# A change to a kernel

A Trainium2 kernel in Tile for eight cores. Each change is traced through the code before it is run; then its result is given, and at the end why.

## The inputs

From the reference program:

~~~python
D_MODEL = 1024
BATCH = 1
SEQ = 1024
DEPTH = 1
N_HEADS = 8
QK_NOPE_DIM = 64
QK_ROPE_DIM = 32
QK_DIM = QK_NOPE_DIM + QK_ROPE_DIM
V_DIM = 64
Q_LORA = 256
KV_LORA = 256
ROPE_THETA = 10000.0
Q_BLOCK = 128
F_GROUPS = 4
F_GROUP_DIM = 128
F_DIM = F_GROUPS * F_GROUP_DIM
N_BRANCH = 2
IN_DIM = Q_LORA + KV_LORA + QK_ROPE_DIM + F_DIM + N_BRANCH * D_MODEL
SPLITS = (Q_LORA, Q_LORA + KV_LORA, Q_LORA + KV_LORA + QK_ROPE_DIM, Q_LORA + KV_LORA + QK_ROPE_DIM + F_DIM)
PEER_HEADS = 8
PEER_NKEYS = 128
PEER_EXPERTS = PEER_NKEYS * PEER_NKEYS
PEER_QDIM = 256
PEER_HALF = PEER_QDIM // 2
PEER_TOPK = 16
PEER_CHUNK = 128
DN_ALPHA = (2.0 * DEPTH) ** 0.25
DN_BETA = (8.0 * DEPTH) ** -0.25
LN_EPS = 1e-5
RMS_EPS = 1e-6
kernel_name = "hybrid_mla_fnet_peer_deepnorm_encoder"
_drawn_inputs = setup_float32
def setup_float32(seed: int = 0) -> dict:
    key = jax.random.key(0)
    ks = jax.random.split(key, 24)
    f32 = jnp.float32
    def nrm(k, shape, scale):
        return jax.random.normal(k, shape, f32) * scale
    L = DEPTH
    return {
        'x': nrm(ks[0], (BATCH, SEQ, D_MODEL), 1.0),
        'ln0_g': 1.0 + nrm(ks[1], (D_MODEL,), 0.02),
        'ln0_b': nrm(ks[2], (D_MODEL,), 0.02),
        'w_in': nrm(ks[3], (L, D_MODEL, IN_DIM), D_MODEL ** -0.5),
        'b_in': nrm(ks[4], (L, IN_DIM), 0.02),
        'q_norm_g': 1.0 + nrm(ks[5], (L, Q_LORA), 0.02),
        'kv_norm_g': 1.0 + nrm(ks[6], (L, KV_LORA), 0.02),
        'w_uq': nrm(ks[7], (L, Q_LORA, N_HEADS * QK_DIM), Q_LORA ** -0.5),
        'w_uk': nrm(ks[8], (L, KV_LORA, N_HEADS * QK_NOPE_DIM), KV_LORA ** -0.5),
        'w_uv': nrm(ks[9], (L, KV_LORA, N_HEADS * V_DIM), DN_BETA * KV_LORA ** -0.5),
        'w_o_attn': nrm(ks[10], (L, N_HEADS * V_DIM, D_MODEL), (N_HEADS * V_DIM) ** -0.5),
        'w_fourier': nrm(ks[11], (L, F_DIM, D_MODEL), DN_BETA * F_DIM ** -0.5),
        'w_out': nrm(ks[12], (L, D_MODEL, D_MODEL), DN_BETA * D_MODEL ** -0.5),
        'b_out': nrm(ks[13], (L, D_MODEL), 0.02),
        'ln1_g': 1.0 + nrm(ks[14], (L, D_MODEL), 0.02),
        'ln1_b': nrm(ks[15], (L, D_MODEL), 0.02),
        'peer_w_q': nrm(ks[16], (L, D_MODEL, PEER_HEADS * PEER_QDIM), D_MODEL ** -0.5),
        'peer_keys': nrm(ks[17], (L, PEER_HEADS, 2, PEER_NKEYS, PEER_HALF), PEER_HALF ** -0.5),
        'peer_w_u': nrm(ks[18], (L, PEER_EXPERTS, D_MODEL), D_MODEL ** -0.5),
        'peer_w_v': nrm(ks[19], (L, PEER_EXPERTS, D_MODEL), DN_BETA),
        'ln2_g': 1.0 + nrm(ks[20], (L, D_MODEL), 0.02),
        'ln2_b': nrm(ks[21], (L, D_MODEL), 0.02),
    }
def setup_float32(seed=0):
    import zlib
    import numpy as np
    out = dict(_drawn_inputs(seed))
    spreads = {}
    factors = {'b_in': 3.416, 'q_norm_g': 8.0, 'kv_norm_g': 8.0, 'ln2_g': 2.958, 'ln2_b': 2.748}
    for name, (base, spread) in spreads.items():
        noise = np.random.default_rng([zlib.crc32(name.encode()), seed]).standard_normal(out[name].shape)
        drawn = base * np.exp(spread * noise) if base else spread * noise
        out[name] = __import__('jax').numpy.asarray(drawn.astype(out[name].dtype))
    for name, factor in factors.items():
        out[name] = (out[name] * factor).astype(out[name].dtype)
    return out
def setup_inputs():
    return {k: jnp.asarray(v).astype(jnp.bfloat16) for k, v in setup_float32(0).items()}
~~~

## The kernel

This version passes the check below. Parts that the changes do not touch are left out, as marked.

~~~python
import math
import ml_dtypes
import numpy as np
import concourse.bass as bass
import concourse.tile as tile
from concourse import mybir
from concourse.kernels.custom_comms.mesh import (
    tile_mesh_allgather_device,
    tile_mesh_alltoall_device,
    tile_mesh_reducescatter_device,
)
BF = mybir.dt.bfloat16
F32 = mybir.dt.float32
HF = mybir.dt.float16
I32 = mybir.dt.int32
# ... lines 16 to 18 left out
GROUPS = [list(range(8))]
WORLD = ("core_a", "core_b", "hbm")
ALPHA = 2.0 ** 0.25
LN_EPS = 1e-5
RMS_EPS = 1e-6
PAIRS = [(i, j) for i in range(16) for j in range(16) if (i + 1) * (j + 1) <= 16]
NC_ = len(PAIRS)
# ... lines 26 to 33 stand in the diff
def _tables():
    s = np.arange(1024)
    out = np.zeros((8, 128, 8, 2, 128), np.float32)
# ... lines 37 to 52 left out
    identb = np.eye(128).astype(ml_dtypes.bfloat16)
# ... lines 54 to 57 left out
    ints = np.zeros((128, 128 + NC_), np.int32)
    ints[:, :128] = np.arange(128)
    ints[:, 128:] = [i * 16 + j for i, j in PAIRS]
    return dft_s, small, identb, rope, ints
def kernel(tc, ins, outs):
# ... lines 63 to 70 left out
    t_ints = nc.inline_tensor(ints, name="tab_ints")
    pid = nc.sync.partition_id()
    V, S, G, T = nc.vector, nc.scalar, nc.gpsimd, nc.tensor
    def rowb(name):
        ap = ins[name]
        ap = ap[0, :] if len(ap.shape) == 2 else ap[:]
        return ap.partition_broadcast(128)
    def after(dma, first):
        tc.add_manual_dep(dma.ins, first.ins.name,
                          mybir.DependencyInfo(mybir.DependencyClass.Sync, mybir.DependencyReason.DATA), reason="issue order")
    with (
        tc.sbuf_pool(name="per", bufs=1) as per,
        tc.psum_pool(name="ps", bufs=1) as psp,
    ):
        def one(name):
            return psp.tile([128, 512], F32, name=name, tag="one", bufs=8)
        def oneh(name, dt=HF):
            return psp.tile([128, 1024], dt, name=name, tag="one", bufs=8)
        early_cm = tc.sbuf_pool(name="early", bufs=1)
        early = early_cm.__enter__()
        x_sb = early.tile([128, 1024], BF, name="x_sb", tag="x_sb")
        nc.sync.dma_start(x_sb[:], ins["x"][0, :, :])
        rows = early.tile([1, 2, 1024], BF, name="rows")
        nc.sync.dma_start(rows[:, 0, :], ins["ln0_g"][:].unsqueeze(0))
        nc.sync.dma_start(rows[:, 1, :], ins["ln0_b"][:].unsqueeze(0))
        rows2 = early.tile([1, 3, 1024], BF, name="rows2")
        b_in = early.tile([1, 3104], BF, name="b_in")
        qrow = early.tile([1, 512], BF, name="qrow")
        def row(dst, name):
            ap = ins[name]
            nc.scalar.dma_start(dst, ap[:, :] if len(ap.shape) == 2 else ap[:].unsqueeze(0))
# ... lines 102 to 104 left out
        w_in = ins["w_in"][0].rearrange("(k p) c -> p k c", p=128)
        csm = per.tile([128, 7, 128], HF, name="csm")
        nc.sync.dma_start(csm[:], t_small[:, :].rearrange("p (a b) -> p a b", a=7))
        ident = csm[:, 0, :]
        wa = early.tile([128, 8, 1056], BF, name="wa", tag="RA", bufs=1)
        nc.sync.dma_start(wa[:, :, 256:544], w_in[:, :, 256:544])
        rp = early.tile([128, 64], F32, name="rp")
        nc.sync.dma_start(rp[:], t_rope[bass.ds(pid * 128, 128), :])
        nc.sync.dma_start(wa[:, :, 0:256], w_in[:, :, 0:256])
        w_uk = early.tile([128, 2, 512], BF, name="w_uk")
        nc.sync.dma_start(w_uk[:], ins["w_uk"][0].rearrange("(k p) c -> p k c", p=128))
        w_uv = early.tile([128, 2, 512], BF, name="w_uv")
        nc.sync.dma_start(w_uv[:], ins["w_uv"][0].rearrange("(k p) c -> p k c", p=128))
# ... lines 118 to 125 stand in the diff
        row(rows2[:, 1, :], "ln1_b")
        row(rows2[:, 2, :], "b_out")
        zt = early.tile([128, 512], HF, name="zt")
        V.memset(zt[:], 0.0)
        ones_row = per.tile([1, 128], BF, name="ones_row")
        V.memset(ones_row[:], 1.0)
        twos_row = per.tile([1, 128], BF, name="twos_row")
        V.memset(twos_row[:], 2.0)
        neghalf = per.tile([128, 1], F32, name="neghalf")
        V.memset(neghalf[:], -0.5)
        epst = per.tile([128, 1], F32, name="epst")
# ... lines 137 to 142 left out
        def rstd_of(pool, var_ap, eps, name, mul=None):
            t1 = pool.tile([128, 1], F32, name=name + "_v", bufs=1)
            if mul is None:
                V.tensor_scalar(t1[:], var_ap, eps, None, ALU.add)
            else:
                V.tensor_scalar(t1[:], var_ap, mul, eps, ALU.mult, ALU.add)
            t2 = pool.tile([128, 1], F32, name=name + "_r", bufs=1)
            G.tensor_tensor(t2[:], t1[:], neghalf[:], ALU.pow)
            return t2
        def norm_stats(pool, src, name, p=slice(0, 128)):
# ... lines 153 to 158 left out
        def warm_up(n):
            w = one("warm")
            for _ in range(n):
# ... lines 162 to 173 stand in the diff
        h_b = early.tile([128, 1024], HF, name="h_b", tag="h_b")
        hT = early.tile([128, 8, 128], HF, name="hT", tag="hT")
        for n in range(2):
            sl = slice(n * 512, (n + 1) * 512)
            V.scalar_tensor_tensor(t0[:, sl], x_sb[:, sl], mv0[:, 0:1], gb0[0][n][:], ALU.subtract, ALU.mult)
        for n in range(2):
            sl = slice(n * 512, (n + 1) * 512)
            V.scalar_tensor_tensor(h_b[:, sl], t0[:, sl], rs0[:], gb0[1][n][:], ALU.mult, ALU.add)
            pt = oneh("hT_ps")
            for k in range(4):
                T.transpose(pt[:, k * 128:(k + 1) * 128], h_b[:, n * 512 + k * 128:n * 512 + (k + 1) * 128], ident)
            (V.tensor_copy if n else S.copy)(hT[:, 4 * n:4 * n + 4].rearrange("p a b -> p (a b)"), pt[:, 0:512])
            if n == 0:
                warm_up(1)
        def proj(ps, w, c0, n, b0_):
            T.matmul(ps, ones_row[:], b_in[:, b0_:b0_ + n], start=True, stop=False)
# ... lines 190 to 196 stand in the diff
        T.matmul(p_qg[:], ones_row[:], qrow[:], start=True, stop=True)
        qg = early.tile([128, 512], BF, name="qg")
        ss = early.tile([128, 2], F32, name="ss")
        sq = early.tile([128, 256], F32, name="sq", bufs=2)
        S.activation(sq[:], p_kv[:, 0:256], ACT.Square, accum_out=ss[:, 1:2])
        S.copy(qg[:], p_qg[:])
# ... lines 203 to 205 left out
        kb = early.tile([128, 32], F32, name="kb")
        V.tensor_tensor(ka[:], kr[:], rp[:, 0:32], ALU.mult)
        V.tensor_tensor(kb[:, 0:16], kr[:, 16:32], rp[:, 32:48], ALU.mult)
        rkv = rstd_of(early, ss[:, 1:2], RMS_EPS, "rkv", mul=1.0 / 256)
        V.tensor_tensor(kb[:, 16:32], kr[:, 0:16], rp[:, 48:64], ALU.mult)
        V.tensor_tensor(krp[:, 64:96], ka[:], kb[:], ALU.add)
        p_cq = one("p_cq")
        proj(p_cq[:, 0:256], wa, 0, 256, 0)
        cn = early.tile([128, 512], HF, name="cn")
        V.scalar_tensor_tensor(cn[:, 256:512], p_kv[:, 0:256], rkv[:], qg[:, 256:512], ALU.mult, ALU.mult)
        ptk_ = oneh("krT_ps")
        T.transpose(ptk_[:, 0:128], krp[:], ident)
        S.copy(send_k[64:128], ptk_[64:128, 0:128].unsqueeze(1).broadcast_to([64, 8, 128]))
        sq2 = early.tile([128, 256], F32, name="sq", bufs=2)
        S.activation(sq2[:], p_cq[:, 0:256], ACT.Square, accum_out=ss[:, 0:1])
        warm_up(1)
        pt = oneh("cT_ps")
        T.transpose(pt[:, 0:128], cn[:, 256:384], ident)
        T.transpose(pt[:, 128:256], cn[:, 384:512], ident)
# ... lines 225 to 228 left out
        for i in range(2):
            pk = one("pk")
# ... lines 231 to 236 left out
            else:
                S.copy(send_k[0:64, 0:4, :].rearrange("p a b -> p (a b)"), pk[0:64, :])
        tile_mesh_allgather_device(tc, KT[0:97], send_k[0:97].rearrange("p a b -> p (a b)"), "R p f -> S p R f", replica_groups=GROUPS)
        pv = one("pv")
        for k in range(2):
            T.matmul(pv[:], cT[:, k, :], w_uv[:, k, :], start=(k == 0), stop=(k == 1))
        V.scalar_tensor_tensor(cn[:, 0:256], p_cq[:, 0:256], rq[:], qg[:, 0:256], ALU.mult, ALU.mult)
        S.copy(send_v[:, :, 0:64], pv[:].rearrange("p (h v) -> p h v", h=8))
        ptc = oneh("ptc")
        T.transpose(ptc[:, 0:128], cn[:, 0:128], ident)
        T.transpose(ptc[:, 128:256], cn[:, 128:256], ident)
        cqT = early.tile([128, 2, 128], HF, name="cqT")
        V.tensor_copy(cqT[:].rearrange("p a b -> p (a b)"), ptc[:, 0:256])
        warm_up(2)
        qs = early.tile([128, 8, 96], F32, name="qs", tag="f4", bufs=2)
        qsf = qs[:].rearrange("p a b -> p (a b)")
        for n0, n in ((0, 512), (512, 256)):
            p_q = one("p_q")
# ... lines 255 to 261 stand in the diff
        S.copy(zs[:], p_z[:])
        VZ = early.tile([128, 8448], HF, name="VZ", tag="RA", bufs=1)
        Vt = VZ[:, 0:4160].rearrange("p (r f) -> p r f", r=8)
        evz = VZ[:, 4160:8256].rearrange("p (r f) -> p r f", r=8)
        tile_mesh_allgather_device(tc, Vt, send_v[:].rearrange("p a b -> p (a b)"), "R p f -> S p R f", replica_groups=GROUPS)
        tile_mesh_allgather_device(tc, evz, zs[:], "R p f -> S p R f", replica_groups=GROUPS)
# ... lines 268 to 271 left out
        V.tensor_tensor(q1[:], qs[:, :, 64:96], rp[:, 0:32].unsqueeze(1).broadcast_to([128, 8, 32]), ALU.mult)
        V.tensor_tensor(q2[:, :, 0:16], qs[:, :, 80:96], rp[:, 32:48].unsqueeze(1).broadcast_to([128, 8, 16]), ALU.mult)
        V.tensor_tensor(q2[:, :, 16:32], qs[:, :, 64:80], rp[:, 48:64].unsqueeze(1).broadcast_to([128, 8, 16]), ALU.mult)
        V.tensor_tensor(qa[:, :, 64:96], q1[:], q2[:], ALU.add)
        QT = early.tile([97, 8, 128], HF, name="QT")
        ptq = oneh("ptq")
        for h in range(8):
            T.transpose(ptq[0:96, h * 128:(h + 1) * 128], qa[:, h, 0:96], ident)
        V.tensor_copy(QT[0:96].rearrange("p a b -> p (a b)"), ptq[0:96, :])
        QT2 = early.tile([97, 8, 128], HF, name="QT2", tag="x_sb")
        oT_in = early.tile([128, 8, 64], HF, name="oT_in")
        mx = early.tile([128, 8, 2], F32, name="mx")
        dft = early.tile([128, 8, 256], HF, name="dft", tag="dft")
        gt = early.tile([128, 2048], HF, name="gt")
        def pass_a(h):
            first = None
            for n in range(2):
                pa = one("pa")
                mm = T.matmul(pa[:], QT[0:96, h, :], KT[0:96, 4 * n:4 * n + 4, h * 128:(h + 1) * 128], start=True, stop=True)
                first = first or mm
# ... lines 292 to 294 left out
        def turn_q(h):
            ptq2 = oneh("ptq2")
            T.transpose(ptq2[0:97, 0:128], qa[:, h, :], ident)
            S.copy(QT2[:, h, :], ptq2[0:97, 0:128])
        PTs = {}
        def pass_b(h):
            PT = early.tile([128, 1024], HF, name="PT", tag="PT", bufs=3)
            PTs[h] = PT
            for n in range(2):
                pb = one("pb")
                for r in range(4):
                    T.matmul(pb[:, r * 128:(r + 1) * 128], KT[0:97, 4 * n + r, h * 128:(h + 1) * 128], QT2[:, h, :], start=True, stop=True)
                S.activation(PT[:, n * 512:(n + 1) * 512], pb[:], ACT.Exp)
        def values(h):
            for r in range(8):
# ... lines 310 to 316 stand in the diff
        for i, dst in ((0, g1), (1, b1)):
            for n in range(2):
                pgb = one("pgb")
                T.matmul(pgb[:], ones_row[:], rows2[:, i, n * 512:(n + 1) * 512], start=True, stop=True)
                S.copy(dst[:, n * 512:(n + 1) * 512], pgb[:])
        def gate_steps(n, cuts):
# ... lines 323 to 329 stand in the diff
            yield
        firsts = [pass_a(0), pass_a(1)]
        steps = gate_steps(2, (1, 3, 5))
        next(steps)
        turn_q(0)
        firsts.append(pass_a(2))
        next(steps)
        turn_q(1)
        pos = [one("po0"), None]
        rc = early.tile([128, 2, 4], F32, name="rc")
        oT = early.tile([128, 4, 128], HF, name="oT")
        def finish_o(i):
            po4 = pos[i][:, 0:260].rearrange("p (h v) -> p h v", h=4)
            V.reciprocal(rc[:, i, :].unsqueeze(2), po4[:, :, 64:65])
            V.tensor_tensor(oT_in[:, 4 * i:4 * i + 4, :], po4[:, :, 0:64], rc[:, i, :].unsqueeze(2).broadcast_to([128, 4, 64]), ALU.mult)
        def turn_o(i):
            pto = oneh("pto")
            of = oT_in[:, 4 * i:4 * i + 4, :].rearrange("p h v -> p (h v)")
            for k in range(2):
                T.transpose(pto[:, k * 128:(k + 1) * 128], of[:, k * 128:(k + 1) * 128], ident)
# ... lines 350 to 355 stand in the diff
                firsts.append(pass_a(h + 3))
# ... lines 357 to 371 stand in the diff
                finish_o(0)
                pos[1] = one("po1")
            if h + 2 < 8:
# ... lines 375 to 383 left out
        for g in range(4):
            pu = one("pu")
            for s in range(8):
                T.matmul(pu[:, 0:256], evz[:, s, g * 128:(g + 1) * 128], dft[:, s, :], start=(s == 0), stop=(s == 7))
# ... lines 388 to 391 left out
        yT = early.tile([128, 4, 128], HF, name="yT")
        py = one("py")
        for g in range(4):
            T.matmul(py[:, g * 128:(g + 1) * 128], csm[:, 1, :], UV[:, g, 0, :], start=True, stop=False)
# ... lines 396 to 421 stand in the diff
        def turn_m(n):
            ptm = oneh("ptm")
            for k in range(4):
                T.transpose(ptm[:, k * 128:(k + 1) * 128], mb[:, n * 512 + k * 128:n * 512 + (k + 1) * 128], ident)
# ... lines 426 to 432 stand in the diff
        mix(0, 0)
        turn_m(1)
        mix(1, 0)
        r1 = early.tile([128, 1024], F32, name="r1", tag="f4", bufs=2)
        st1 = early.tile([128, 2, 6], F32, name="st1")
        for n in range(2):
            sl = slice(n * 512, (n + 1) * 512)
# ... lines 440 to 513 stand in the diff
                expert_a(i // 2, i % 2)
        sv = late.tile([128, 8, 2, 16], F32, name="sv")
        for hc in range(16):
            h, c = divmod(hc, 2)
            V.max(sv[:, h, c, 0:8], sp[:, hc, :])
# ... lines 519 to 524 stand in the diff
        for j in range(2):
            V.tensor_copy(si2[:, :, :, :, j], si_i[:].rearrange("p (h c i) -> p c h i", h=8, c=2))
        cand = late.tile([128, 8, NC_], F32, name="cand")
        o = 0
        for i0, i1 in ((0, 1), (1, 2), (2, 3), (3, 4), (4, 5), (5, 8), (8, 16)):
            n, w = i1 - i0, 16 // (i0 + 1)
            V.tensor_tensor(cand[:, :, o:o + n * w].rearrange("p h (a b) -> p h a b", a=n),
                            sv[:, :, 0, i0:i1].unsqueeze(3).broadcast_to([128, 8, n, w]),
                            sv[:, :, 1, 0:w].unsqueeze(2).broadcast_to([128, 8, n, w]), ALU.add)
            o += n * w
        V.scalar_tensor_tensor(cand[:].bitcast(I32), cand[:].bitcast(I32), -256,
                               cint[:, 128:].unsqueeze(1).broadcast_to([128, 8, NC_]), ALU.bitwise_and, ALU.bitwise_or)
        cv = late.tile([128, 8, 16], F32, name="cv")
        for h in range(8):
            V.max(cv[:, h, 0:8], cand[:, h, :])
# ... lines 540 to 548 stand in the diff
        cvi = cv[:].bitcast(I32)
        V.tensor_scalar(ij[:, 0], cvi, 4, 15, ALU.logical_shift_right, ALU.bitwise_and)
# ... lines 551 to 557 stand in the diff
            V.tensor_tensor(eq[:], ijf[:, c].unsqueeze(2).broadcast_to([128, 8, 16, 16]), io16, ALU.is_equal)
            e4 = eq[:].rearrange("p h i k -> p (h i) k").rearrange("p m (k j) -> p m k j", j=2)
# ... lines 560 to 580 stand in the diff
        grt = []
        iota2 = csm[:, 5:7, :].rearrange("p a b -> p (a b)").rearrange("p (b j) -> p b j", j=2).unsqueeze(1).broadcast_to([128, 4, 128, 2])
        LR = {}
        def hot(c, t0):
            return rT[:, c, t0:t0 + 8].rearrange("p (t j) -> p t j", j=2).unsqueeze(2).broadcast_to([128, 4, 128, 2])
        def onehots(v):
            L = late.tile([128, 4, 128, 2], HF, name="L", tag="L", bufs=2)
            R = late.tile([128, 4, 128, 2], HF, name="R", tag="R", bufs=2)
            V.tensor_tensor(L[:], iota2, hot(1, v * 8), ALU.is_equal)
            V.tensor_tensor(R[:], iota2, hot(0, v * 8), ALU.is_equal)
            V.tensor_tensor(R[:], R[:], hot(2, v * 8), ALU.mult)
            LR[v] = (L, R)
        def gate_group(u):
            q, uu = divmod(u, 4)
            if uu == 0:
                gsl.append(late.tile([128, 8, 16, 16], BF, name="gs", tag="gs", bufs=2))
            L, R = LR[u // 2]
            pgm = one("pgm")
            for i in range(4):
                tp, j = divmod((u % 2) * 4 + i, 2)
                T.matmul(pgm[:, i * 128:(i + 1) * 128], L[:, tp, :, j], R[:, tp, :, j], start=True, stop=True)
            gs = gsl[q]
            S.copy(gs[:].rearrange("p r a t -> p (r a) t")[:, :, uu * 4:(uu + 1) * 4], pgm[:].rearrange("p (t a) -> p a t", t=4))
            if uu == 3:
                if q % 4 == 0:
                    grt.append(late.tile([128, 4, 8, 16, 16], BF, name=f"gr{q // 4}", tag=f"gr{q // 4}"))
# ... lines 607 to 650 stand in the diff
            rs2 = late.tile([128, 1], F32, name=f"rs2{i}")
# ... lines 652 to 658 stand in the diff
            rq = late.tile([128, 256], F32, name="rq")
            V.scalar_tensor_tensor(rq[:], h1q[:], ALPHA, ysq[:], ALU.mult, ALU.add)
# ... lines 661 to 664 left out
            V.scalar_tensor_tensor(mq[:, 1:2], mq[:, 0:1], mq[:, 0:1], mq[:, 1:2], ALU.mult, ALU.add)
            pm = one("pm")
# ... lines 667 to 671 left out
            V.scalar_tensor_tensor(nv[:], ms[:, 0:1], ms[:, 0:1], ms[:, 1:2], ALU.mult, ALU.subtract)
            sq_ = late.tile([128, 1], F32, name="sq_")
            S.activation(sq_[:], nv[:], ACT.Sqrt, bias=epst[:], scale=-1.0)
            V.scalar_tensor_tensor(tq[:], rq[:], ms[:, 0:1], gbq[:, 0, :], ALU.subtract, ALU.mult)
            rr = late.tile([128, 1], F32, name="rr")
            V.reciprocal(rr[:], sq_[:])
            oq = late.tile([128, 256], BF, name="oq")
            V.scalar_tensor_tensor(oq[:], tq[:], rr[:], gbq[:, 1, :], ALU.mult, ALU.add)
            oallq = late.tile([128, 8, 256], BF, name="oallq", tag="gr1")
            tile_mesh_allgather_device(tc, oallq[:], oq[:], "R p f -> S p R f", replica_groups=GROUPS)
            for q in range(2):
                (nc.scalar if q else nc.sync).dma_start(out[0].rearrange("(r p) (q f) -> p q r f", p=128, q=4)[96 + 16 * q:112 + 16 * q], oallq[64 * q:64 * q + 64])
# ... lines 684 to 704 stand in the diff
                V.tensor_copy(ysrc[:, 768:1024], yy[1][:, 256:512])
            if p < 6:
                tile_mesh_reducescatter_device(tc, ysum[p // 4][16 * p:16 * p + 16, :], ysrc[:], "R (S p) f -> S p f", replica_groups=GROUPS)
            else:
                tile_mesh_reducescatter_device(tc, ysq[64 * (p - 6):64 * (p - 6) + 64, :], ysrc[:], "R (S p) (q f) -> S (p q) f", {"q": 4}, replica_groups=GROUPS)
# ... lines 710 to 714 left out
        late_order.__exit__(None, None, None)
        late_cm.__exit__(None, None, None)
~~~

## The check

Each version is built for the chip and then run in the instruction-level simulator with its race detector on. The run must end, and the outputs must be finite and agree with the reference within bounds. A version can fail by a data race, a semaphore race, a deadlock, NaN or inf, wrong values, a read of memory that it has not written, or a refusal by the build. The simulator fills memory that was never written with NaN and refuses most reads of bytes that still belong to an earlier tile. Tile gives a tile its slot at its first write; tiles of one tag take their slots in the order in which the code first writes them, while other ready work may be reordered; a deadlock over slots is found when the kernel is built.

## Change 1, to the kernel above

~~~diff
--- before.py
+++ after.py
@@ -26,8 +26,6 @@
 def input_shard_spec():
     return {
         "x": (None, WORLD, None),
-        "peer_w_q": (None, None, WORLD),
-        "peer_keys": (None, WORLD, None, None, None),
         "peer_w_u": (None, WORLD, None),
         "peer_w_v": (None, WORLD, None),
     }
@@ -118,8 +116,8 @@
         w_uq = early.tile([128, 2, 768], BF, name="w_uq")
         nc.sync.dma_start(w_uq[:], ins["w_uq"][0].rearrange("(k p) c -> p k c", p=128))
         nc.sync.dma_start(wa[:, :, 544:1056], w_in[:, :, 544:1056])
-        wg = per.tile([128, 8, 2048], BF, name="wg", tag="W1")
-        nc.sync.dma_start(wg[:, 0:4, 1024:1536], w_in[:, 0:4, 2080:2592])
+        wg = {n: per.tile([128, 8, 512], BF, name=f"wg{n}", tag=f"W1{n}") for n in (2, 3, 0, 1)}
+        nc.sync.dma_start(wg[2][:, 0:4, :], w_in[:, 0:4, 2080:2592])
         identb = per.tile([128, 128], BF, name="identb")
         nc.scalar.dma_start(identb[:], t_identb[:, :])
         row(rows2[:, 0, :], "ln1_g")
@@ -162,12 +160,16 @@
                 T.matmul(w[:], zt[:, 0:128], zt[:], start=True, stop=True)
         order_cm = tc.manual_schedule(engines={mybir.EngineType.PE, mybir.EngineType.DVE, mybir.EngineType.Activation})
         order_cm.__enter__()
+        gb0 = [[one(f"gb0{i}{n}") for n in range(2)] for i in range(2)]
+        def spread_row(i, n):
+            T.matmul(gb0[i][n][:], ones_row[:], rows[:, i, n * 512:(n + 1) * 512], start=True, stop=True)
         warm_up(6)
-        gb0 = [[one(f"gb0{i}{n}") for n in range(2)] for i in range(2)]
-        for i in range(2):
-            for n in range(2):
-                T.matmul(gb0[i][n][:], ones_row[:], rows[:, i, n * 512:(n + 1) * 512], start=True, stop=True)
-        warm_up(2)
+        spread_row(0, 0)
+        warm_up(3)
+        spread_row(0, 1)
+        spread_row(1, 0)
+        spread_row(1, 1)
+        warm_up(3)
         mv0 = norm_stats(early, x_sb, "ln0")
         rs0 = rstd_of(early, mv0[:, 1:2], LN_EPS, "ln0")
         t0 = early.tile([128, 1024], F32, name="t0", tag="f4", bufs=2)
@@ -190,7 +192,7 @@
             for k in range(8):
                 T.matmul(ps, hT[:, k, :], w[:, k, c0:c0 + n], start=False, stop=(k == 7))
         send_k = early.tile([128, 8, 128], HF, name="send_k")
-        KT = early.tile([128, 8, 1024], HF, name="KT")
+        KT = early.tile([128, 8, 1024], HF, name="KT", tag="RB")
         p_kv = one("p_kv")
         proj(p_kv[:, 0:288], wa, 256, 288, 256)
         p_qg = one("p_qg")
@@ -255,7 +257,7 @@
             for k in range(2):
                 T.matmul(p_q[:, 0:n], cqT[:, k, :], w_uq[:, k, n0:n0 + n], start=(k == 0), stop=(k == 1))
             qcopy = S.activation(qsf[:, n0:n0 + n], p_q[:, 0:n], ACT.Copy, scale=96.0 ** -0.5)
-        after(nc.sync.dma_start(wg[:, 4:8, 1024:1536], w_in[:, 4:8, 2080:2592]), qcopy)
+        after(nc.sync.dma_start(wg[2][:, 4:8, :], w_in[:, 4:8, 2080:2592]), qcopy)
         p_z = one("p_z")
         proj(p_z[:], wa, 544, 512, 544)
         zs = early.tile([128, 512], HF, name="zs")
@@ -310,7 +312,7 @@
                 T.matmul(pos[h // 4][:, (h % 4) * 65:(h % 4) * 65 + 65], PTs[h][:, r * 128:(r + 1) * 128], Vt[:, r, h * 65:(h + 1) * 65], start=(r == 0), stop=(r == 7))
         def gate(n):
             pg = one("pg")
-            proj(pg[:], wg, n * 512, 512, 1056 + n * 512)
+            proj(pg[:], wg[n], 0, 512, 1056 + n * 512)
             S.activation(gt[:, n * 512:(n + 1) * 512], pg[:], ACT.Tanh, scale=0.5)
         g1 = early.tile([128, 1024], BF, name="g1", tag="g01")
         b1 = early.tile([128, 1024], BF, name="b1", tag="b01")
@@ -323,7 +325,7 @@
             pg = one("pg")
             T.matmul(pg[:], ones_row[:], b_in[:, 1056 + n * 512:1568 + n * 512], start=True, stop=False)
             for k in range(8):
-                T.matmul(pg[:], hT[:, k, :], wg[:, k, n * 512:(n + 1) * 512], start=False, stop=(k == 7))
+                T.matmul(pg[:], hT[:, k, :], wg[n][:, k, :], start=False, stop=(k == 7))
                 if k in cuts:
                     yield
             S.activation(gt[:, n * 512:(n + 1) * 512], pg[:], ACT.Tanh, scale=0.5)
@@ -350,6 +352,7 @@
             V.tensor_copy(oT[:, 2 * i:2 * i + 2].rearrange("p a b -> p (a b)"), pto[:, 0:256])
         def load(dst, src, h):
             after(nc.sync.dma_start(dst, src), firsts[h])
+        wo = []
         for h in range(8):
             pass_b(h)
             if h + 3 < 8:
@@ -357,15 +360,12 @@
             if h == 0:
                 load(dft[:], t_dft[bass.ds(pid * 128, 128), :].rearrange("p (a b) -> p a b", a=8), 0)
                 for n in (3, 0, 1):
-                    load(wg[:, :, n * 512:(n + 1) * 512], w_in[:, :, 1056 + n * 512:1568 + n * 512], 3)
-                wo = per.tile([128, 16, 1024], BF, name="wo", tag="W2")
-                load(wo[:, 4:8, :], ins["w_fourier"][0].rearrange("(k p) c -> p k c", p=128), 3)
-                load(wo[:, 0:4, :], ins["w_o_attn"][0].rearrange("(k p) c -> p k c", p=128), 3)
-                load(wo[:, 8:16, :], ins["w_out"][0].rearrange("(k p) c -> p k c", p=128), 3)
-                keys = early.tile([128, 2, 128], BF, name="keys")
-                load(keys[:], ins["peer_keys"][0, 0].rearrange("c n k -> n c k"), 3)
-                wq = per.tile([128, 8, 256], BF, name="wq")
-                load(wq[:], ins["peer_w_q"][0].rearrange("(k p) c -> p k c", p=128), 3)
+                    load(wg[n][:], w_in[:, :, 1056 + n * 512:1568 + n * 512], 3)
+                for i, (name, r0) in enumerate((("w_fourier", 0), ("w_o_attn", 0), ("w_out", 0), ("w_out", 512))):
+                    wo.append(per.tile([128, 4, 1024], BF, name=f"wo{i}", tag=f"W2{i}"))
+                    load(wo[i][:], ins[name][0, r0:r0 + 512, :].rearrange("(k p) c -> p k c", p=128), 3)
+                keys = early.tile([128, 16, 128], BF, name="keys", tag="dft")
+                nc.sync.dma_start(keys[:], ins["peer_keys"][0].rearrange("h c n k -> n (h c) k"))
             if h:
                 values(h - 1)
             if h == 4:
@@ -396,26 +396,32 @@
             T.matmul(py[:, g * 128:(g + 1) * 128], csm[:, 2, :], UV[:, g, 1, :], start=False, stop=True)
         V.tensor_copy(yT[:].rearrange("p a b -> p (a b)"), py[:])
         gate(1)
-        wu = ins["peer_w_u"][0].rearrange("(a b) d -> b a d", b=128)
-        wraw = per.tile([128, 16, 1024], BF, name="wraw", tag="W1")
-        for a in (0, 4, 8, 12):
-            nc.sync.dma_start(wraw[:, a:a + 4, :], wu[:, a:a + 4, :])
+        wqd = ins["peer_w_q"][0].rearrange("(j k d) c -> j d k c", j=4, k=8)
+        wq = [early.tile([128, 4, 2048], BF, name=f"wq{i}", tag=tag) for i, tag in enumerate(("RB", "RA"))]
+        for i in range(2):
+            for k in range(0, 4, 2):
+                nc.sync.dma_start(wq[i][:, k:k + 2, :], wqd[:, :, 4 * i + k:4 * i + k + 2, :])
+        wud = ins["peer_w_u"][0].rearrange("(m e) (j d) -> j e m d", e=32, j=4)
+        wraw = [per.tile([128, 4, 4, 256], BF, name=f"wraw{i}", tag=f"W1{n}") for i, n in enumerate((2, 3, 0, 1))]
+        def load_wu(a):
+            return nc.sync.dma_start(wraw[a // 4][:, a % 4:a % 4 + 2].rearrange("p a i d -> p (a i) d"), wud[:, :, 4 * a:4 * a + 8, :])
+        load_wu(0)
         ha = early.tile([128, 1024], F32, name="ha")
         S.activation(ha[:], h_b[:], ACT.Copy, scale=ALPHA)
         m1 = early.tile([128, 1024], F32, name="m1", tag="f4", bufs=2)
         m2 = early.tile([128, 1024], F32, name="m2", tag="f4", bufs=2)
         mb = early.tile([128, 1024], HF, name="mb", tag="mb")
         mT = early.tile([128, 8, 128], HF, name="mT", tag="hT")
-        keysT = per.tile([128, 2, 128], BF, name="keysT")
+        keysT = early.tile([128, 16, 128], BF, name="keysT")
         for n in range(2):
             sl = slice(n * 512, (n + 1) * 512)
             pyf = one("pyf")
             for k in range(4):
-                T.matmul(pyf[:], yT[:, k, :], wo[:, 4 + k, sl], start=(k == 0), stop=(k == 3))
+                T.matmul(pyf[:], yT[:, k, :], wo[0][:, k, sl], start=(k == 0), stop=(k == 3))
             V.scalar_tensor_tensor(m2[:, sl], gt[:, 1024 + n * 512:1536 + n * 512], 1.0, pyf[:], ALU.add, ALU.mult)
             pya = one("pya")
             for k in range(4):
-                T.matmul(pya[:], oT[:, k, :], wo[:, k, sl], start=(k == 0), stop=(k == 3))
+                T.matmul(pya[:], oT[:, k, :], wo[1][:, k, sl], start=(k == 0), stop=(k == 3))
             V.scalar_tensor_tensor(m1[:, sl], gt[:, sl], 1.0, pya[:], ALU.add, ALU.mult)
             V.tensor_tensor(mb[:, sl], m1[:, sl], m2[:, sl], ALU.add)
         pr = [one("pr0"), one("pr1")]
@@ -426,7 +432,7 @@
             S.copy(mT[:, 4 * n:4 * n + 4].rearrange("p a b -> p (a b)"), ptm[:, 0:512])
         def mix(n, k0):
             for k in range(k0, k0 + 4):
-                T.matmul(pr[n][:], mT[:, k, :], wo[:, 8 + k, n * 512:(n + 1) * 512], start=False, stop=(k == 7))
+                T.matmul(pr[n][:], mT[:, k, :], wo[2 + k0 // 4][:, k - k0, n * 512:(n + 1) * 512], start=False, stop=(k == 7))
         turn_m(0)
         for n in range(2):
             T.matmul(pr[n][:], twos_row[:], rows2[:, 2, n * 512:(n + 1) * 512], start=True, stop=False)
@@ -440,74 +446,76 @@
             mix(n, 4)
             V.scalar_tensor_tensor(r1[:, sl], pr[n][:], 0.5, ha[:, sl], ALU.mult, ALU.add)
             V.bn_stats(st1[:, n, :], r1[:, sl])
-        ptk = oneh("ptk", BF)
-        for k in range(2):
-            T.transpose(ptk[:, k * 128:(k + 1) * 128], keys[:, k, :], identb[:])
-        S.copy(keysT[:].rearrange("p a b -> p (a b)"), ptk[:, 0:256])
-        wuT = per.tile([128, 16, 8, 128], BF, name="wuT", tag="W2")
-        turned = {}
-        def turn_wu(a):
-            ptw = turned[a] = oneh("ptw", BF)
+        for i in range(2):
+            ptk = oneh("ptk", BF)
             for k in range(8):
-                T.transpose(ptw[:, k * 128:(k + 1) * 128], wraw[:, a, k * 128:(k + 1) * 128], identb[:])
-        def keep_wu(a, copy):
-            copy(wuT[:, a].rearrange("p k b -> p (k b)"), turned[a][:])
-        for a in range(5):
-            turn_wu(a)
-        for a in range(3):
-            keep_wu(a, S.copy)
+                T.transpose(ptk[:, k * 128:(k + 1) * 128], keys[:, 8 * i + k, :], identb[:])
+            S.copy(keysT[:, 8 * i:8 * i + 8].rearrange("p a b -> p (a b)"), ptk[:])
+        warm_up(10)
         mv1 = early.tile([128, 2], F32, name="mv1")
         V.bn_aggr(mv1[:], st1[:].rearrange("p a b -> p (a b)"))
         rs1 = rstd_of(early, mv1[:, 1:2], LN_EPS, "ln1")
         t1 = early.tile([128, 1024], F32, name="t1", tag="f4", bufs=2)
-        h1_b = per.tile([128, 1024], HF, name="h1_b")
-        h1T = [per.tile([128, 4, 128], HF, name=f"h1T{n}") for n in range(2)]
-        XT = [per.tile([128, 8, 4, 128], HF, name=f"XT{n}") for n in range(2)]
+        h1_b = per.tile([128, 8, 4, 32], HF, name="h1_b")
+        h1T = early.tile([128, 8, 128], HF, name="h1T")
+        XT = per.tile([128, 8, 8, 128], HF, name="XT", tag="XT")
         for n in range(2):
             sl = slice(n * 512, (n + 1) * 512)
             V.scalar_tensor_tensor(t1[:, sl], r1[:, sl], mv1[:, 0:1], g1[:, sl], ALU.subtract, ALU.mult)
+        def kd(ap, j):
+            return ap[:, 256 * j:256 * j + 256].rearrange("p (k d) -> p k d", k=8)
+        for j in range(4):
+            V.scalar_tensor_tensor(h1_b[:, :, j, :], kd(t1, j), rs1[:], kd(b1, j), ALU.mult, ALU.add)
         for n in range(2):
-            sl = slice(n * 512, (n + 1) * 512)
-            V.scalar_tensor_tensor(h1_b[:, sl], t1[:, sl], rs1[:], b1[:, sl], ALU.mult, ALU.add)
             pt = oneh("h1T_ps")
             for k in range(4):
-                T.transpose(pt[:, k * 128:(k + 1) * 128], h1_b[:, n * 512 + k * 128:n * 512 + (k + 1) * 128], ident)
-            (V.tensor_copy if n else S.copy)(h1T[n][:].rearrange("p a b -> p (a b)"), pt[:, 0:512])
-            tile_mesh_allgather_device(tc, XT[n][:].rearrange("p r k t -> p r (k t)"), h1T[n][:].rearrange("p k t -> p (k t)"),
-                                       "R p f -> S p R f", replica_groups=GROUPS)
-        for a in range(3, 16):
-            if a > 4:
-                turn_wu(a)
-            keep_wu(a, S.copy if a % 2 else V.tensor_copy)
+                T.transpose(pt[:, k * 128:(k + 1) * 128], h1_b[:, 4 * n + k].rearrange("p j d -> p (j d)"), ident)
+            (V.tensor_copy if n else S.copy)(h1T[:, 4 * n:4 * n + 4].rearrange("p a b -> p (a b)"), pt[:, 0:512])
+        tile_mesh_allgather_device(tc, XT[:].rearrange("p r k t -> p r (k t)"), h1T[:].rearrange("p k t -> p (k t)"),
+                                   "R p f -> S p R f", replica_groups=GROUPS)
+        wuT = [per.tile([128, 4, 8, 128], BF, name=f"wuT{i}", tag=f"W2{i}") for i in range(4)]
+        def turn_wu(a):
+            V.transpose(wuT[a // 4][:, a % 4].rearrange("p k b -> p (k b)"),
+                        wraw[a // 4][:, a % 4].rearrange("p i (k d) -> p k i d", d=32))
+        turn_wu(0)
+        turn_wu(1)
+        cint = per.tile([128, 128 + NC_], I32, name="cint")
+        nc.sync.dma_start(cint[:], t_ints[:, :])
+        qT = early.tile([128, 16, 128], HF, name="qT")
+        sp = per.tile([128, 16, 128], F32, name="sp", tag="sp")
+        pqs = [one(f"pq{m}") for m in range(4)]
+        def scores(m):
+            pss = one("pss")
+            for j in range(4):
+                hc = 4 * m + j
+                T.matmul(pss[:, j * 128:(j + 1) * 128], qT[:, hc, :], keysT[:, hc, :], start=True, stop=True)
+            V.scalar_tensor_tensor(sp[:, m * 4:(m + 1) * 4].bitcast(I32), pss[:].rearrange("p (a b) -> p a b", a=4).bitcast(I32), -128,
+                                   cint[:, 0:128].unsqueeze(1).broadcast_to([128, 4, 128]), ALU.bitwise_and, ALU.bitwise_or)
+        for m in range(4):
+            for j in range(4):
+                hc = 4 * m + j
+                for k in range(8):
+                    T.matmul(pqs[m][:, j * 128:(j + 1) * 128], wq[k // 4][:, k % 4, hc * 128:(hc + 1) * 128], h1T[:, k, :], start=(k == 0), stop=(k == 7))
+            S.copy(qT[:, 4 * m:4 * m + 4].rearrange("p a b -> p (a b)"), pqs[m][:])
+            if m:
+                scores(m - 1)
+        scores(3)
         order_cm.__exit__(None, None, None)
         early_cm.__exit__(None, None, None)
         late_cm = tc.sbuf_pool(name="late", bufs=1, reuse_waits="tile")
         late = late_cm.__enter__()
-        cint = late.tile([128, 128 + NC_], I32, name="cint")
-        nc.sync.dma_start(cint[:], t_ints[:, :])
-        qT = late.tile([128, 2, 1024], HF, name="qT", tag="gr0")
-        pqs = [[one(f"pq{n}{c}") for c in range(2)] for n in range(2)]
-        for kk in range(2):
-            for n in range(2):
-                for c in range(2):
-                    for k in range(4):
-                        T.matmul(pqs[n][c][:], wq[:, 4 * kk + k, c * 128:(c + 1) * 128], XT[kk][:, 4 * n:4 * n + 4, k, :],
-                                 start=(kk == 0 and k == 0), stop=(kk == 1 and k == 3))
-                    if kk:
-                        S.copy(qT[:, c, n * 512:(n + 1) * 512], pqs[n][c][:])
-        sp = late.tile([128, 16, 128], F32, name="sp", tag="sp")
-        for m in range(4):
-            pss = one("pss")
-            for j in range(4):
-                r, c = divmod(m * 4 + j, 2)
-                T.matmul(pss[:, j * 128:(j + 1) * 128], qT[:, c, r * 128:(r + 1) * 128], keysT[:, c, :], start=True, stop=True)
-            V.scalar_tensor_tensor(sp[:, m * 4:(m + 1) * 4].bitcast(I32), pss[:].rearrange("p (a b) -> p a b", a=4).bitcast(I32), -128,
-                                   cint[:, 0:128].unsqueeze(1).broadcast_to([128, 4, 128]), ALU.bitwise_and, ALU.bitwise_or)
+        late_order = tc.manual_schedule(engines={mybir.EngineType.PE, mybir.EngineType.DVE, mybir.EngineType.Activation})
+        late_order.__enter__()
         hg = late.tile([128, 16, 8, 8, 16], BF, name="hg", tag="hg")
+        got_xt = []
         def expert_a(a, n):
             ph = one("ph")
             for k in range(8):
-                T.matmul(ph[:], wuT[:, a, k, :], XT[k // 4][:, :, k % 4, 64 * n:64 * n + 64], start=(k == 0), stop=(k == 7))
+                mm = T.matmul(ph[:], wuT[a // 4][:, a % 4, k, :], XT[:, :, k, 64 * n:64 * n + 64], start=(k == 0), stop=(k == 7))
+                if not got_xt:
+                    got_xt.append(mm)
+                    for aa in range(2, 16, 2):
+                        after(load_wu(aa), mm)
             S.activation(hg[:, a, 4 * n:4 * n + 4].rearrange("p q r t -> p r q t"), ph[:].rearrange("p (r q t) -> p r q t", r=8, q=4), ACT.Gelu)
         def products(i0, i1):
             for i in range(i0, i1):
@@ -519,6 +527,10 @@
             sp2 = late.tile([128, 128], F32, name="sp2", bufs=2)
             V.match_replace(sp2[:], sv[:, h, c, 0:8], sp[:, hc, :], -3.0e38)
             V.max(sv[:, h, c, 8:16], sp2[:])
+            if hc == 0:
+                products(0, 1)
+            if hc in (7, 15):
+                turn_wu(2 if hc == 7 else 3)
         si_i = late.tile([128, 256], I32, name="si_i")
         V.tensor_scalar(si_i[:], sv[:].rearrange("p a b c -> p (a b c)").bitcast(I32), 127, None, ALU.bitwise_and)
         si2 = late.tile([128, 2, 8, 16, 2], HF, name="si2")
@@ -540,9 +552,10 @@
             cd2 = late.tile([128, NC_], F32, name="cd2", bufs=2)
             V.match_replace(cd2[:], cv[:, h, 0:8], cand[:, h, :], -3.0e38)
             V.max(cv[:, h, 8:16], cd2[:])
+        turn_wu(4)
+        products(1, 10)
         dv = late.tile([128, 8, 16], F32, name="dv")
         V.tensor_tensor(dv[:], cv[:], cv[:, :, 0:1].broadcast_to([128, 8, 16]), ALU.subtract)
-        products(0, 7)
         ex = late.tile([128, 8, 16], F32, name="ex")
         S.activation(ex[:], dv[:], ACT.Exp)
         ij = late.tile([128, 2, 8, 16], I32, name="ij")
@@ -551,7 +564,8 @@
         V.tensor_scalar(ij[:, 1], cvi, 15, None, ALU.bitwise_and)
         ijf = late.tile([128, 2, 8, 16], HF, name="ijf")
         V.tensor_copy(ijf[:], ij[:])
-        route = late.tile([128, 8, 3, 16], HF, name="route")
+        route = late.tile([128, 3, 8, 16], HF, name="route")
+        turn_wu(5)
         io16 = csm[:, 3:5, :].rearrange("p a b -> p (a b)").rearrange("p (i k) -> p i k", i=16).unsqueeze(1).broadcast_to([128, 8, 16, 16])
         for c in range(2):
             eq = late.tile([128, 8, 16, 16], HF, name="eq", tag="gr1")
@@ -560,21 +574,19 @@
             V.tensor_tensor(e4, e4, si2[:, c].rearrange("p h i j -> p (h i) j").unsqueeze(2).broadcast_to([128, 128, 8, 2]), ALU.mult)
             for w in (8, 4, 2):
                 V.tensor_tensor(eq[:, :, 0:w, :], eq[:, :, 0:w, :], eq[:, :, w:2 * w, :], ALU.add)
-            V.tensor_tensor(route[:, :, c, :], eq[:, :, 0, :], eq[:, :, 1, :], ALU.add)
+            V.tensor_tensor(route[:, c], eq[:, :, 0, :], eq[:, :, 1, :], ALU.add)
+            turn_wu(6 + c)
         sm = late.tile([128, 8], F32, name="sm")
         V.reduce_sum(sm[:], ex[:], axis=AX.X)
         rsm = late.tile([128, 8], F32, name="rsm")
         V.reciprocal(rsm[:], sm[:])
-        V.tensor_tensor(route[:, :, 2, :], ex[:], rsm[:].unsqueeze(2).broadcast_to([128, 8, 16]), ALU.mult)
-        rin = late.tile([128, 8, 3, 16], HF, name="rin")
-        tile_mesh_alltoall_device(tc, rin[:].rearrange("p r c k -> p r (c k)"), route[:].rearrange("p r c k -> p r (c k)"), replica_groups=GROUPS)
-        products(7, 15)
-        rch = late.tile([128, 3, 8, 16], HF, name="rch")
-        V.tensor_copy(rch[:], rin[:].rearrange("p r c k -> p c r k"))
+        V.tensor_tensor(route[:, 2], ex[:], rsm[:].unsqueeze(2).broadcast_to([128, 8, 16]), ALU.mult)
+        turn_wu(8)
+        products(10, 18)
         rT = late.tile([128, 3, 128], HF, name="rT")
         ptr = oneh("ptr")
         for c in range(3):
-            T.transpose(ptr[:, c * 128:(c + 1) * 128], rch[:, c].rearrange("p h k -> p (h k)"), ident)
+            T.transpose(ptr[:, c * 128:(c + 1) * 128], route[:, c].rearrange("p h k -> p (h k)"), ident)
         V.tensor_copy(rT[:].rearrange("p a b -> p (a b)"), ptr[:, 0:384])
         gr = []
         gsl = []
@@ -607,44 +619,52 @@
                 grq = grt[-1][:, q % 4]
                 tile_mesh_alltoall_device(tc, grq.rearrange("p r a t -> p r (a t)"), gs[:].rearrange("p r a t -> p r (a t)"), replica_groups=GROUPS)
                 gr.append(grq)
-        wv = per.tile([128, 16, 1024], BF, name="wv", tag="W1")
-        wvd = ins["peer_w_v"][0].rearrange("(a b) d -> b a d", b=128)
-        for a in range(0, 16, 4):
-            nc.sync.dma_start(wv[:, a:a + 4, :], wvd[:, a:a + 4, :])
         def weigh(p, a):
             hv = hg[:, a:a + 8, p]
             V.tensor_tensor(hv, hv, gr[p][:, :, a:a + 8, :].rearrange("p r a t -> p a r t"), ALU.mult)
-        late_order = tc.manual_schedule(engines={mybir.EngineType.PE, mybir.EngineType.DVE, mybir.EngineType.Activation})
-        late_order.__enter__()
         onehots(0)
+        turn_wu(9)
         onehots(1)
-        products(15, 16)
-        for v in range(16):
-            products(16 + v, 17 + v)
-            gate_group(2 * v)
-            gate_group(2 * v + 1)
-            if v + 2 < 16:
-                onehots(v + 2)
-            if v >= 4 and v % 2 == 0:
-                weigh(v // 2 - 2, 0)
+        v = 0
+        made = 2
+        a = 10
+        for i in range(18, 32):
+            products(i, i + 1)
+            while v < 16 and v < (i - 17) * 16 / 13:
+                gate_group(2 * v)
+                gate_group(2 * v + 1)
+                v += 1
+                if made < 16:
+                    onehots(made)
+                    made += 1
+                if a < 16 and v % 2 == 0:
+                    turn_wu(a)
+                    a += 1
+        wv = [per.tile([128, 4, 1024], BF, name=f"wv{i}", tag=f"W1{n}") for i, n in enumerate((2, 3, 0, 1))]
+        wvd = ins["peer_w_v"][0].rearrange("(a b) d -> b a d", b=128)
+        for i in range(4):
+            nc.sync.dma_start(wv[i][:], wvd[:, 4 * i:4 * i + 4, :])
+        weigh(0, 0)
         ysum = [late.tile([128, 1024], BF, name=f"ysum{i}") for i in range(2)]
         ysq = late.tile([128, 256], BF, name="ysq")
         o_b = late.tile([128, 1024], BF, name="o_b")
-        gb2 = late.tile([128, 2, 1024], BF, name="gb2", tag="sp")
+        gb2 = per.tile([128, 2, 1024], BF, name="gb2", tag="sp")
         nc.sync.dma_start(gb2[:, 0], rowb("ln2_g"))
         nc.sync.dma_start(gb2[:, 1], rowb("ln2_b"))
         gbq = late.tile([128, 2, 256], BF, name="gbq")
         for i, name in enumerate(("ln2_g", "ln2_b")):
             nc.sync.dma_start(gbq[:, i, :], ins[name][0].rearrange("(q f) -> q f", q=4).unsqueeze(0).broadcast_to([32, 4, 256]))
         h1q = late.tile([128, 256], HF, name="h1q")
-        nc.sync.dma_start(h1q[:], h1_b[96:128, :].rearrange("p (q f) -> p q f", q=4))
+        for q in range(4):
+            nc.sync.dma_start(h1q[:].rearrange("(p q) f -> p q f", q=4)[:, q].rearrange("p (k d) -> p k d", k=8), h1_b[96:128, :, q, :])
         quad = late.tile([128, 128], F32, name="quad")
         nc.sync.dma_start(quad[:], t_quad[:, :])
         r2 = late.tile([128, 1024], F32, name="r2", tag="gs", bufs=2)
         t2 = late.tile([128, 1024], F32, name="t2", tag="gs", bufs=2)
         def finish(i):
             p = (slice(0, 64), slice(64, 96))[i]
-            V.scalar_tensor_tensor(r2[p], h1_b[p], ALPHA, ysum[i][p], ALU.mult, ALU.add)
+            for j in range(4):
+                V.scalar_tensor_tensor(kd(r2[p], j), h1_b[p, :, j, :], ALPHA, kd(ysum[i][p], j), ALU.mult, ALU.add)
             mv2 = norm_stats(late, r2, f"ln2{i}", p)
             sd = late.tile([128, 1], F32, name=f"sd{i}")
             S.activation(sd[p], mv2[p, 1:2], ACT.Sqrt, bias=epst[p])
@@ -652,7 +672,7 @@
             V.reciprocal(rs2[p], sd[p])
             V.scalar_tensor_tensor(t2[p], r2[p], mv2[p, 0:1], gb2[p, 0], ALU.subtract, ALU.mult)
             V.scalar_tensor_tensor(o_b[p], t2[p], rs2[p], gb2[p, 1], ALU.mult, ALU.add)
-            oall = late.tile([128, 8, 1024], BF, name="oall1", tag="gr0") if i else per.tile([128, 8, 1024], BF, name="oall0", tag="W2")
+            oall = late.tile([128, 8, 1024], BF, name="oall1", tag="gr0") if i else per.tile([128, 8, 1024], BF, name="oall0", tag="XT")
             tile_mesh_allgather_device(tc, oall[p], o_b[p], "R p f -> S p R f", replica_groups=GROUPS)
             nc.sync.dma_start(out[0].rearrange("(r p) f -> p r f", p=128)[p], oall[p])
         def finish_quarters():
@@ -684,21 +704,20 @@
         weigh(0, 8)
         for p in range(8):
             if p + 1 < 8:
+                weigh(p + 1, 0)
                 weigh(p + 1, 8)
-            if p + 6 < 8:
-                weigh(p + 6, 0)
             yy = [one("yy0"), one("yy1")]
             ysrc = late.tile([128, 1024], BF, name="ysrc", tag="ysrc", bufs=2)
             if p < 7:
                 for a in range(16):
                     for n in range(2):
-                        T.matmul(yy[n][:], hg[:, a, p].rearrange("p r t -> p (r t)"), wv[:, a, n * 512:(n + 1) * 512], start=(a == 0), stop=(a == 15))
+                        T.matmul(yy[n][:], hg[:, a, p].rearrange("p r t -> p (r t)"), wv[a // 4][:, a % 4, n * 512:(n + 1) * 512], start=(a == 0), stop=(a == 15))
                 for n in range(2):
                     S.copy(ysrc[:, n * 512:(n + 1) * 512], yy[n][:])
             else:
                 for n in range(2):
                     for a in range(16):
-                        T.matmul(yy[n][:], hg[:, a, p].rearrange("p r t -> p (r t)"), wv[:, a, n * 512:(n + 1) * 512], start=(a == 0), stop=(a == 15))
+                        T.matmul(yy[n][:], hg[:, a, p].rearrange("p r t -> p (r t)"), wv[a // 4][:, a % 4, n * 512:(n + 1) * 512], start=(a == 0), stop=(a == 15))
                     if n == 0:
                         S.copy(ysrc[:, 0:512], yy[0][:])
                 S.copy(ysrc[:, 512:768], yy[1][:, 0:256])
~~~

### Trace

1. Hunks in order.
- The shard spec drops `peer_w_q` and `peer_keys`, so each core holds them whole.
- `wg` becomes four tiles (tags `W12`, `W13`, `W10`, `W11`).
- `gb0` rows are spread between warm-ups.
- `KT` gets tag `RB`.
- `wo` becomes four tiles (`W20` to `W23`), and `keys` takes tag `dft`.
- `wq` takes `RB` and `RA`. `wraw` takes the `W1` tags with a permuted load.
- `keysT`, `h1T` and `qT` move to early; `h1_b`, `XT`, `sp` and `cint` are in per.
- `wuT` is made by `V.transpose` instead of PE.
- Queries and scores are computed per token for all 16 (head, half) pairs.
- The late manual order opens earlier. The route all-to-all goes.
- `wv` becomes four tiles; `gb2` takes `sp`, `oall0` takes `XT`.

2. PSUM at the start. Tag `one` has 8 slots. `gb0` is created before `warm_up(6)` but takes slots at first write: one warm tile, `gb000`, another warm tile, then three more. Each warm tile is only written by PE. Six tiles at most by the last warm-up, so this fits.

3. Gates. Old `wg[:, k, n*512:(n+1)*512]` is now `wg[n][:, k, :]`. `wg[2]` is filled by halves 0:4 and 4:8; `for n in (3, 0, 1)` fills the others. Every k of every n has a writer, and `proj(pg[:], wg[n], 0, ...)` indexes columns 0 to 511.

4. Does `keys` on tag `dft` deadlock? Its DMA is written in the code at h = 0, while `dft` is read later by `pu`. Both are 4096 bytes in one slot. The first write of `keys` needs the release of `dft`, which depends on all its accessors, `pu` among them. `pu` needs `evz` and `dft`, not `keys`. The `dft` load precedes `keys` in code, and the manual order lists PE, DVE and Activation only. No cycle shows.

5. `wq[0]` is 4*2048*2 = 16384 bytes in `RB`, equal to `KT`. `wq[1]` is 16384 in `RA`, whose slot is 8*1056*2 = 16896. `KT` is last read in the passes and `evz` in `pu`; both precede the query matmuls, which come last in the early order.

6. Feature order. `wqd` splits rows as (j k d), with j = 4, k = 8, d = 32, and puts (j, d) on partitions: feature 256j + 32k + d at partition 32j + d. `kd(t1, j)` gives columns 256j + 32k + d, stored in `h1_b[:, k, j, d]`. Transposing `h1_b[:, k]` as (j d) puts token columns at partition 32j + d. The contraction agrees for every k.

7. Expert weights. `wud` has rows 32m + e and columns 256j + d'. `load_wu(0)` takes m = 0 to 7 into a = 0, 1 and i = 0 to 3. Partition 32j + e holds expert 128a + 32i + e. `V.transpose` streams order k, i, d: eight by four blocks of 32. The Trainium skill's Vector page says VectorE transposes 32x32 blocks independently. The result at partition 32j + d, column 128k + 32i + e, is feature 256j + 32k + d of expert 128a + 32i + e. That is the layout `wuT[a // 4][:, a % 4, k, :]` needs. For a = 15, m is 60 to 63, inside 64. Operands are bf16 in SBUF, the input with three free dims.

8. Who writes `wraw` before each turn? `load_wu(0)` covers a = 0 and 1. The first `expert_a` matmul then triggers aa = 2 to 14. That matmul reads `wuT[0]` a = 0, turned earlier, and `XT`. On DVE, `turn_wu(2)` stands after hc = 7, after `products(0, 1)`. No edge runs from that first matmul back to `turn_wu(2)`.

9. Expert order. `products(i)` needs a = i // 2.
- `products(1, 10)` reaches a = 4, after `turn_wu(4)`.
- `products(10, 18)` reaches 8, after `turn_wu(8)`. a = 9 is turned before the loop.
- At i = 18 the bound is 1.23, so v goes 0, 1, 2 and turns 10, used at i = 20.
- At i = 20 the bound is 3.69, v reaches 4, and 11 is turned before i = 22.
- At i = 22 v reaches 6 and turns 12. At i = 27 the bound is 12.3; v has passed 12 and 15 is turned, before i = 30.
- At i = 30 the bound is 16, so all 32 gate groups run.

One-hots stay ahead: `made` starts at 2 and grows with v.

10. Scores. `pqs[m]` packs four groups j into one bank, each finishing k = 0 to 7 before the next. `start` clears the bank's bits but not its data, so finished groups keep their sums. Four `pq` plus `pss` fit eight slots. `qT[:, hc]` as stationary gives tokens on partitions, and `sp[:, hc]` matches hc = 2h + c. Bitwise work on `pss` is unchanged.

11. Routing without the exchange. `route[:, c]` is [tokens, h, k]; the transpose gives `rT` with (h, k) on partitions and local tokens in columns, 128 by 128. `L` and `R` contract over all 128 choices of one token. That equals the old result after `rin` and `rch`.

12. Late buffers. `weigh(0, 0)`, `weigh(0, 8)`, then both halves of p + 1 for p = 0 to 6: all eight p, both halves, once. `gb2` (4096) fits `sp` (8192), written after the `V.max` and `match_replace` readers. `oall0` is 16384 in `XT`. Could a peer write it while this core's experts read `XT`? The collective's internals are left out; `oall0` claims the slot only after `XT`'s accessors.

13. `h1q` puts quarter q of row p at partition 4p + q, with dim 0 stepping four partitions and later dims inside the row. The skill's DMA page warns about later dims stepping partitions, which this is not.

14. Space in bytes while early and per both live.
- Per: 32768 (`W1`) + 32768 (`W2`) + 16384 (`XT`) + 8192 (`sp`) + 2048 + 1792 + 712 + 768 = 95432.
- Printed early tiles of 256 bytes or more come to about 121152, so 216584 in all.
- The former version gives about 204608 by the same count.

The SBUF page puts the usable size near 208 KiB, 212992, out of 229376 active. The growth is 11976. Read plainly this is over by 3592. Yet the passing version, with `send_v`, `cT`, `qa`, `q1`, `q2` and `UV` left out of its count, already comes to roughly the same 208 KiB. Their tags, and the scratch reserve in this build, are not printed, so the total cannot be settled. This stays open as a refusal by the build.

15. Weighing. Layouts, turn order, tag chains and PSUM slots close. The riskiest new access is the read of `wraw` by `turn_wu`, closed by `load_wu(0)` and by `after(load_wu(aa), mm)` with steps 8 and 9. The one unclosed fault is space, which would be met at the build. The forecast is a pass, with a refusal for space as the main alternative.

Verdict before the run: it passes the check (chance of passing: 58 in 100).

### Result

The version was refused by the build.

~~~text
ValueError: Not enough space for pool "early" with 124.5625 kb per partition, max_allocated=0 in MemoryType.SB. There was 114.5625 kb per partition left
Pool allocated at kernel.py:103
~~~

## Trying a fix

Step 14 found this fault and left it open. Pool "early" asks for 124.5625 KiB and 114.5625 KiB are left beside "per", so the excess is exactly 10 KiB. The new `keysT`, `qT` and `h1T` add that much; dead early slots can hold them.

~~~diff
--- before.py
+++ after.py
@@ -110,5 +110,5 @@
         nc.sync.dma_start(rp[:], t_rope[bass.ds(pid * 128, 128), :])
         nc.sync.dma_start(wa[:, :, 0:256], w_in[:, :, 0:256])
-        w_uk = early.tile([128, 2, 512], BF, name="w_uk")
+        w_uk = early.tile([128, 2, 512], BF, name="w_uk", tag="w_uk")
         nc.sync.dma_start(w_uk[:], ins["w_uk"][0].rearrange("(k p) c -> p k c", p=128))
         w_uv = early.tile([128, 2, 512], BF, name="w_uv")
@@ -276,5 +276,5 @@
         V.tensor_tensor(q2[:, :, 16:32], qs[:, :, 64:80], rp[:, 48:64].unsqueeze(1).broadcast_to([128, 8, 16]), ALU.mult)
         V.tensor_tensor(qa[:, :, 64:96], q1[:], q2[:], ALU.add)
-        QT = early.tile([97, 8, 128], HF, name="QT")
+        QT = early.tile([97, 8, 128], HF, name="QT", tag="w_uk")
         ptq = oneh("ptq")
         for h in range(8):
@@ -285,5 +285,5 @@
         mx = early.tile([128, 8, 2], F32, name="mx")
         dft = early.tile([128, 8, 256], HF, name="dft", tag="dft")
-        gt = early.tile([128, 2048], HF, name="gt")
+        gt = early.tile([128, 2048], HF, name="gt", tag="gt")
         def pass_a(h):
             first = None
@@ -407,5 +407,5 @@
             return nc.sync.dma_start(wraw[a // 4][:, a % 4:a % 4 + 2].rearrange("p a i d -> p (a i) d"), wud[:, :, 4 * a:4 * a + 8, :])
         load_wu(0)
-        ha = early.tile([128, 1024], F32, name="ha")
+        ha = early.tile([128, 1024], F32, name="ha", tag="ha")
         S.activation(ha[:], h_b[:], ACT.Copy, scale=ALPHA)
         m1 = early.tile([128, 1024], F32, name="m1", tag="f4", bufs=2)
@@ -413,5 +413,5 @@
         mb = early.tile([128, 1024], HF, name="mb", tag="mb")
         mT = early.tile([128, 8, 128], HF, name="mT", tag="hT")
-        keysT = early.tile([128, 16, 128], BF, name="keysT")
+        keysT = early.tile([128, 16, 128], BF, name="keysT", tag="gt")
         for n in range(2):
             sl = slice(n * 512, (n + 1) * 512)
@@ -458,5 +458,5 @@
         t1 = early.tile([128, 1024], F32, name="t1", tag="f4", bufs=2)
         h1_b = per.tile([128, 8, 4, 32], HF, name="h1_b")
-        h1T = early.tile([128, 8, 128], HF, name="h1T")
+        h1T = early.tile([128, 8, 128], HF, name="h1T", tag="mb")
         XT = per.tile([128, 8, 8, 128], HF, name="XT", tag="XT")
         for n in range(2):
@@ -482,5 +482,5 @@
         cint = per.tile([128, 128 + NC_], I32, name="cint")
         nc.sync.dma_start(cint[:], t_ints[:, :])
-        qT = early.tile([128, 16, 128], HF, name="qT")
+        qT = early.tile([128, 16, 128], HF, name="qT", tag="ha")
         sp = per.tile([128, 16, 128], F32, name="sp", tag="sp")
         pqs = [one(f"pq{m}") for m in range(4)]
~~~

Sharing saves 4096 + 4096 + 2048 bytes, exactly the excess, and `QT` on `w_uk` gives 2048 spare. Each earlier tile is last read before its successor's first write in code order, so no slot cycle should arise; for `w_uk` that rests on left-out lines. By count "late" needs about 109000 of 117312 bytes. The main risk is a fault the refusal hid, such as the shapes given to `V.transpose` or the slot order of `keys`. Chance of passing: 62 in 100.

The patched version was refused by the build.

~~~text
ValueError: Unable to balance aps with more than 3 dims for APs wq0_759 and peer_w_q with shapes [128, 2, 1, 2048] and [4, 32, 2, 2048]; aps [[8192, 128], [2048, 2], [1, 1], [1, 2048]] and [[524288, 4], [2048, 32], [65536, 2], [1, 2048]]
Generated at kernel.py:403
ant_traceback:   File "test.py", line 543, in test_kernel
_ret = kernel(tc, ins, outs)
File "kernel.py", line 403, in kernel
nc.sync.dma_start(wq[i][:, k:k + 2, :], wqd[:, :, 4 * i + k:4 * i + k + 2, :])
I-761:  SP DMACopy wait:S[PE_88]>=244 wait:S[DMAHW5_88]>=48 wait:S[DMAHOSTGEN1_88]>=16 wait:S[collective_0_88]>=16 out=[sym_ap(wq0_759)] in=[sym_ap(peer_w_q)] queue=qSPDynamicHW mode=Copy oob_is_err=True cce_op=AluOpType.bypass single_packet=False ant_dge_precooked=False  update:S[DMAHW5_88]+=16 layer=timed_kernel
~~~

### A second try, on top of the first

The run shows that the space fault is gone and that another one it hid now shows. The message names `wq0_759` with shape [128, 2, 1, 2048] against `peer_w_q` with [4, 32, 2, 2048]. The source steps are 524288 for j, 2048 for d, 65536 for k and 1 for c. None of them merge, because k stands between (j, d) and c, so the source has four dims where the copy takes three. The change's `wqd` load in halves of k set this off. `load_wu` has the same form: its `wud` slice is [4, 32, 8, 256] with steps 256, 1024, 32768 and 1. A repair must keep each side within three dims and the same layout. One copy per j does so, writing partitions 32j to 32j + 31; every copy of `load_wu` then needs its own edge in `expert_a`.

~~~diff
--- before.py
+++ after.py
@@ -400,10 +400,11 @@
         wq = [early.tile([128, 4, 2048], BF, name=f"wq{i}", tag=tag) for i, tag in enumerate(("RB", "RA"))]
         for i in range(2):
-            for k in range(0, 4, 2):
-                nc.sync.dma_start(wq[i][:, k:k + 2, :], wqd[:, :, 4 * i + k:4 * i + k + 2, :])
+            for j in range(4):
+                nc.sync.dma_start(wq[i][32 * j:32 * j + 32], wqd[j, :, 4 * i:4 * i + 4, :])
         wud = ins["peer_w_u"][0].rearrange("(m e) (j d) -> j e m d", e=32, j=4)
         wraw = [per.tile([128, 4, 4, 256], BF, name=f"wraw{i}", tag=f"W1{n}") for i, n in enumerate((2, 3, 0, 1))]
         def load_wu(a):
-            return nc.sync.dma_start(wraw[a // 4][:, a % 4:a % 4 + 2].rearrange("p a i d -> p (a i) d"), wud[:, :, 4 * a:4 * a + 8, :])
+            return [nc.sync.dma_start(wraw[a // 4][32 * j:32 * j + 32, a % 4:a % 4 + 2].rearrange("p a i d -> p (a i) d"), wud[j, :, 4 * a:4 * a + 8, :])
+                    for j in range(4)]
         load_wu(0)
         ha = early.tile([128, 1024], F32, name="ha", tag="ha")
@@ -516,5 +517,6 @@
                     got_xt.append(mm)
                     for aa in range(2, 16, 2):
-                        after(load_wu(aa), mm)
+                        for dma in load_wu(aa):
+                            after(dma, mm)
             S.activation(hg[:, a, 4 * n:4 * n + 4].rearrange("p q r t -> p r q t"), ph[:].rearrange("p (r q t) -> p r q t", r=8, q=4), ACT.Gelu)
         def products(i0, i1):
~~~

Each `wq` copy is now [32, 4, 2048] on both sides and each `load_wu` copy [32, 8, 256], three dims at most, with the same bytes at the same places. The refused instruction already carried its semaphore waits, which suggests that slots were assigned without a deadlock. There are now 8 and 32 copies. Left as risks are the four-dim read of `V.transpose`, the `h1q` copies that step four partitions, and numeric or race faults not yet reached. Chance of passing: 66 in 100.

The patched version passed the check.

The pass confirms both faults cured, though not on a chip, where the patched version was not run. No run tested one shared tag alone. `QT` on `w_uk` exceeds the shortage and may add a wait; it rests on left-out lines. The second cause's "because k stands between (j, d) and c" is wrong for j and d: k lies between them in memory, so 32 * 2048 = 65536, not 524288. The new layout stays.

## Why change 1 failed

Space is reserved per pool, and within a pool, without `offset=`, only tiles of one tag share slots. An early tile whose life is over still costs its bytes until the pool closes, and "per" stays open beside it. Early grows by 9728 bytes, since `keys` on tag `dft` gives back 512. Per grows by 2248: `sp` and `cint` come in, the old `h1T` pair, `wq` and `keysT` go out. Before the change the growth of 11976 was absent.

The second rule is that a copy has to be expressed in at most three dims on each side, after neighbouring dims whose steps fit have been merged. In `wqd` and `wud` the features are split by j, with k or the column run between one j and the next, so j cannot merge with the dim after it. The old loads, such as "(k p) c -> p k c", had three dims. Fixing j in each copy restores that.

On a chip. The build refuses this version, so no program exists and nothing reaches a chip.

The trace in hindsight. Step 14 reached the place and then dropped it. Its sums recount correctly, yet it wrote "the total cannot be settled" because `send_v`, `cT`, `qa` and others were not counted and the scratch reserve of the build is not printed.

The doubt about the tiles ran the wrong way. Uncounted tiles can only add bytes, so 216584 was a lower bound, already 3592 above the 212992 usable bytes that the step had quoted. That figure has the scratch reserve taken out, and the first message agrees with it: 117312 bytes left and 95432 counted for per make 212744, far below 229376. It puts early at 127552 bytes, 6400 more than the count.

The appeal to the passing version fails as well. By the same count it left at most 8384 bytes, less than the growth.

Step 15 called space "the one unclosed fault" and still forecast a pass. A second fault stood behind it. Steps 6 and 7 checked where each row and column lands, and step 7 counted dims only for the operands of `V.transpose`. Neither counted the dims of the copies from `wqd` and `wud`, although both slices print with four indices. The patched version kept the layout that those steps derived, and it passed.

To carry over. When a change moves tiles into a pool that stays open beside another, add up both pools in bytes and treat the printed tiles as a lower bound: if that alone exceeds the usable SBUF, unseen tiles cannot rescue it. Check also whether each added tile carries the tag of a tile whose life is over. For each new permuted load, count the dims that remain on both sides after merging, besides checking where the elements land.
